# A change to a kernel

A Trainium2 kernel in raw Bass. Each change is traced through the code before it is run; then its result is given, and at the end why.

## The inputs

From the reference program:

~~~python
D_MODEL = 2048
BATCH = 1
SEQ = 512
DEPTH = 1
DEC_BATCH = 8
DEC_SEQ = 4
PAST_LEN = 2048
PAGE_SIZE = 128
D_MIX = D_MODEL
N_GROUPS = 4
D_GROUP = D_MIX // N_GROUPS
HEAD_DIM = 64
N_HEADS_FOX = D_GROUP // HEAD_DIM
N_HEADS_SB = D_GROUP // HEAD_DIM
POOL_WINDOWS = (2, 4, 8, 16)
POOL_MAX = max(POOL_WINDOWS)
POOL_CH = D_GROUP // len(POOL_WINDOWS)
CONV_W = 4
LRU_BLOCKS = 8
LRU_BLOCK_DIM = D_GROUP // LRU_BLOCKS
LRU_C = 8.0
D_FF = 4 * D_MODEL
D_IN = 9 * D_GROUP + N_HEADS_FOX
QBLOCK = 128
FORGET_BIAS = 2.0
EPS = 1e-6
kernel_name = 'hybrid_pool_rglru_fox_stickbreak_step'
~~~

The reference program's inputs, by name, type and shape:

~~~text
x_prompt: float32 [1, 512, 2048]
x_sample: float32 [8, 4, 2048]
cache_fox_kv: float32 [1, 160, 128, 2, 8, 64]
cache_fox_logf: float32 [1, 160, 128, 8]
cache_sb_kv: float32 [1, 160, 128, 2, 8, 64]
state_pool: float32 [1, 8, 15, 512]
state_conv: float32 [1, 8, 3, 512]
state_lru: float32 [1, 8, 512]
page_table: int32 [8, 16]
norm1_g: float32 [1, 2048]
w_in: float32 [1, 2048, 4616]
pool_w: float32 [1, 4, 128, 128]
pool_scale: float32 [1, 512]
conv_w: float32 [1, 4, 512]
conv_b: float32 [1, 512]
lru_wa: float32 [1, 8, 64, 64]
lru_ba: float32 [1, 512]
lru_wx: float32 [1, 8, 64, 64]
lru_bx: float32 [1, 512]
lru_lambda: float32 [1, 512]
fox_bf: float32 [1, 8]
fox_q_g: float32 [1, 64]
fox_k_g: float32 [1, 64]
out_g: float32 [1, 2048]
w_out: float32 [1, 2048, 2048]
norm2_g: float32 [1, 2048]
w_up: float32 [1, 2048, 8192]
w_down: float32 [1, 8192, 2048]
~~~

## The kernel

This version passes the check below. Parts that the changes do not touch are left out, as marked.

~~~python
from contextlib import ExitStack
import numpy as np
import concourse.bass as bass
from concourse import mybir
F32 = mybir.dt.float32
F32R = mybir.dt.float32r
I32 = mybir.dt.int32
ALU = mybir.AluOpType
ACT = mybir.ActivationFunctionType
AX_X = mybir.AxisListType.X
P = 128
D_MODEL, D_GROUP, D_FF = 2048, 512, 8192
SEQ, DEC_BATCH, DEC_SEQ = 512, 8, 4
# ... lines 14 to 19 stand in the diff
HEADS, HEAD_DIM = 8, 64
PAIRS = HEADS // 2
KEYS = PAST + NEW
KT = D_MODEL // P
GT = D_GROUP // P
ROWS = 32
POOL_MAX, CONV_W = 16, 4
LRU_C = 8.0
EPS = 1e-6
MASKED = -1.0e30
CHUNK = 2048
IN_GROUPS, OUT_GROUPS, FF_CHUNKS = 9, 4, 16
C_IN = 1
C_OUT = C_IN + 4 * IN_GROUPS
C_MLP = C_OUT + 4 * OUT_GROUPS
CHUNKS = C_MLP + 8 * FF_CHUNKS
U_POOL, X_LRU, G_LRU, FQ, FK, FV, SQ, SK, SV = range(9)
# ... lines 37 to 58 left out
def build_step(nc, xT, weights, params, consts, dconsts, neg_head, pool_w, lru_w, state_pool,
# ... lines 60 to 62 left out
    BASE = 16512
    A_CONST = BASE
    A_RAW = A_CONST + 8192 + 4096 + 2176
    A_PROJ = A_RAW + 6 * CHUNK * 4
    SLOT = GT * TOK * 4
    A_ACT = A_PROJ + IN_GROUPS * SLOT
    A_END = 229344
    A_KEEP = A_END - 19200
    def at(name, shape, dt, offset):
        return nc.alloc_sbuf_tensor_at(name, shape, dt, offset=offset)
    class Region:
        def __init__(self, start, end):
            self.next, self.end = start, end
        def take(self, name, shape, dt=F32):
            size = int(np.prod(shape[1:])) * 4
            t = at(name, shape, dt, self.next)
            self.next += (size + 31) // 32 * 32
            assert self.next <= self.end, (name, self.next, self.end)
            return t
# ... lines 82 to 84 left out
    logit = r.take("logit", [HEADS, TOK])
# ... lines 86 to 90 left out
    top = r.take("top", [1, P])
    r = Region(A_RAW, A_PROJ)
    w_raw = [r.take(f"w_raw{i}", [P, CHUNK]) for i in range(2)]
# ... lines 94 to 101 stand in the diff
    r = Region(A_ACT, A_KEEP)
    lx = r.take("lx", [P, GT, TOK])
    lr = r.take("lr", [P, GT, TOK])
    li = r.take("li", [P, GT, TOK])
    la = r.take("la", [P, GT, TOK])
    lm = r.take("lm", [P, GT, TOK])
    ext_conv = r.take("ext_conv", [P, GT, DEC_BATCH, CONV_W - 1 + DEC_SEQ])
    seq_a = r.take("seq_a", [P, GT, DEC_BATCH, DEC_SEQ + 1])
    seq_u = r.take("seq_u", [P, GT, DEC_BATCH, DEC_SEQ + 1])
    h0 = r.take("h0", [P, GT, DEC_BATCH])
    last_h = r.take("last_h", [P, GT])
# ... lines 113 to 142 left out
    r = Region(A_PROJ + SV * SLOT, A_PROJ + (SV + 1) * SLOT)
# ... lines 144 to 146 left out
    o_own = r.take("o_own", [P, D_GROUP])
    neg_head_sb = at("neg_head_sb", [HEADS, HEADS * P], F32, A_CONST + 8192)
    d_r = at("d_r", [P, PAGE * 4 + NEW], F32, A_CONST + 8192 + 4096)
# ... lines 150 to 164 stand in the diff
    def dc(name, a=0, n=1):
        return dconst[:, DCONST[name] + a:DCONST[name] + a + n]
    def pcol(name, k=0):
        return par[:, PARAM[name] + k:PARAM[name] + k + 1]
    minus_one = const[0:1, N_CONST - 1:N_CONST]
    def sem(name):
        return ctx.enter_context(nc.semaphore(name))
    consts_in = sem("consts_in")
    x_loaded = [sem(f"x_loaded{i}") for i in range(4)]
    w_loaded = [sem(f"w_loaded{i}") for i in range(2)]
# ... lines 175 to 182 stand in the diff
    rstd = sem("rstd")
    normed = sem("normed")
    a_high = sem("a_high")
    a_low = sem("a_low")
# ... lines 187 to 254 left out
    d_pt = sem("d_pt")
    d_ptsb = sem("d_ptsb")
    d_av = sem("d_av")
# ... lines 258 to 266 stand in the diff
    hid_l = sem("hid_l")
    n_outs = [0]
    class Own:
        def __init__(self, eng, s):
            self.eng, self.s, self.n = eng, s, 0
        def then(self, ins):
            ins.then_inc(self.s, 1)
            self.n += 1
            return self.n
        def wait(self, n=None):
            self.eng.wait_ge(self.s, self.n if n is None else n)
    ENGINES = 5
    def end_stage(eng, n):
        eng.sem_inc(stage_end, 1)
        eng.wait_ge(stage_end, ENGINES * n)
    def load_chunk(sp, c0, i=0, step=0):
        if not (c0 < 2 and step == 0):
            sp.wait_ge(w_low, c0 - 1 + step * i)
        sp.dma_start(w_raw[c0 % 2][:], weights[bass.ds(c0 + step * i, 1)].rearrange("a p n -> (a p) n")
                     ).then_inc(w_loaded[c0 % 2], 16)
    def high_part(act, c0, i=0, step=0):
        act.wait_ge(w_loaded[c0 % 2], 16 * (c0 // 2 + 1) + 8 * step * i)
        if not (c0 < 2 and step == 0):
            act.wait_ge(strips, 4 * (c0 - 1) + 4 * step * i)
        nc.scalar.activation(w_hi[c0 % 2][:], w_raw[c0 % 2][:], ACT.Copy).then_inc(w_high, 1)
    def low_part(dve, c0, i=0, step=0):
# ... lines 293 to 324 stand in the diff
            ready(act, t)
            if t >= t0 + 2:
                act.wait_ge(summed, k - 1)
            elif t0 > 0:
                act.wait_ge(a_low, k - 1)
            nc.scalar.activation(tmp[t % 2][:], src(t), ACT.Square).then_inc(squares, 1)
    def norm_act(act, own, src, jobs, tmp, k0, j0, ready, between=None, squared=False):
# ... lines 332 to 351 stand in the diff
            if t == t0:
                nc.vector.tensor_copy(tmp[2][:], tmp[t % 2][:]).then_inc(summed, 1)
            else:
                dve.wait_ge(summed, k0 + t)
                nc.vector.tensor_tensor(tmp[2][:], tmp[2][:], tmp[t % 2][:], ALU.add).then_inc(summed, 1)
    def norm_dve(dve, src, gain, jobs, tmp, k0, j0, between=None, summed_up=False):
        for j, (t0, n) in enumerate(jobs):
            if not summed_up:
# ... lines 360 to 373 stand in the diff
                nc.vector.scalar_tensor_tensor(out=tmp[t % 2][:], in0=src(t), scalar=gain(t), in1=tmp[3][:],
                                               op0=ALU.mult, op1=ALU.mult).then_inc(normed, 1)
                if t > t0:
                    low(t - 1)
            low(t0 + n - 1)
            dve.wait_ge(a_low, k0 + t0 + n)
    def norm_pe(pe, jobs, tmp, k0, j0):
        for j, (t0, n) in enumerate(jobs):
            pe.wait_ge(summed, k0 + t0 + n)
# ... lines 383 to 389 stand in the diff
    NORMY = [(GT * g, GT) for g in range(4)]
    NORM2 = [(0, KT)]
    y_slot = [Y_POOL, Y_LRU, Y_FOX, Y_SB]
    def y_src(t):
        return proj[:, y_slot[t // GT], t % GT]
    T_OUT = 1 + 4 * IN_GROUPS
    T_MLP = T_OUT + 4 * OUT_GROUPS
    T_LAST = T_MLP + 20 * FF_CHUNKS - 16
    UNITS = 4 * HEADS
    block = ctx.enter_context(nc.Block())
    @block.sync
    def _(sp):
        sp.dma_start(par[:], params).then_inc(consts_in, 16)
        sp.dma_start(const[:], consts).then_inc(consts_in, 16)
        for q in range(4):
# ... lines 405 to 414 stand in the diff
        sp.dma_start(neg_head_sb[:], neg_head).then_inc(signs_in, 16)
        sp.dma_start(pool_w_sb[:], pool_w).then_inc(small_in, 16)
        sp.dma_start(lru_w_sb[:], lru_w).then_inc(small_in, 16)
# ... lines 418 to 420 left out
        sp.dma_start(pool_p, proj[:, U_POOL, :, SEQ - POOL_MAX + 1:SEQ]).then_inc(src_out, 16)
        sp.dma_start(conv_p, proj[:, X_LRU, :, SEQ - CONV_W + 1:SEQ]).then_inc(src_out, 16)
        sp.dma_start(kv_out[3], proj[:, SV]).then_inc(kv_stored, 16)
        sp.dma_start(kv_out[2], proj[:, SK]).then_inc(kv_stored, 16)
        sp.dma_start(kv_out[1], proj[:, FV]).then_inc(kv_stored, 16)
        sp.wait_ge(table_in, 16)
        def load_keys(b, x, cache, first):
            for j in range(4):
                for c in range(4):
# ... lines 430 to 432 left out
                    sp.dma_start(k_ring[:, j, c].rearrange("p h k -> p (h k)"),
                                 cache[bass.ds(page, 1)].rearrange("a p n -> (a p) n")).then_inc(k_loaded[j], 16)
# ... lines 435 to 445 left out
        sp.dma_start(kv_out[0], proj[:, FK]).then_inc(outs, 16)
        sp.wait_ge(new_lf, 1)
        sp.dma_start(logf_out, logit[:]).then_inc(outs, 16)
        n_outs[0] += 2
        sp.wait_ge(lf_rows, 1)
        for b in range(DEC_BATCH):
            r0 = ROWS * (b % 4) + ROWS - HEADS
            k0 = 4 * PAGE + DEC_SEQ * b
            sp.dma_start(decay[r0:r0 + HEADS, b // 4, k0:k0 + DEC_SEQ],
                         logit[:, SEQ + DEC_SEQ * b:SEQ + DEC_SEQ * b + DEC_SEQ]).then_inc(decay_in, 16)
        load_keys(0, 1, sb_k, False)
        with sp.Fori(1, DEC_BATCH) as b:
            load_keys(b, 0, fox_k, False)
            load_keys(b, 1, sb_k, False)
# ... lines 460 to 477 stand in the diff
    @block.gpsimd
    def _(pool):
        own = Own(pool, pool_own)
# ... lines 481 to 486 left out
        nc.gpsimd.tensor_copy(ext_pool[:, :, :, PRE:],
                              proj[:, U_POOL, :, SEQ:].rearrange("p g (b t) -> p g b t", b=DEC_BATCH)
                              ).then_inc(ext_ready, 1)
        for g in range(GT):
# ... lines 491 to 501 left out
            for level in range(g + 1):
# ... lines 503 to 506 left out
                lo = 2 * back - 1
# ... lines 508 to 518 left out
            nc.gpsimd.tensor_tensor(d[:], d[:], u, ALU.subtract).then_inc(pool_diff, 1)
# ... lines 520 to 525 left out
        for j in range(8):
            nc.gpsimd.indirect_dma_start(decay[:, j // 4, PAGE * (j % 4):PAGE * (j % 4) + PAGE], None, logf_cache,
                                         bass.IndirectOffsetOnAxis(ap=idx[:, j:j + 1], axis=0)).then_inc(lf_gather, 16)
        pool.wait_ge(lf_gather, 16 * 9)
        pool.sem_inc(lf_rows, 1)
        pool.wait_ge(pool_diff, GT)
# ... lines 532 to 535 left out
        pool.sem_inc(q_cleared, 1)
        def load_values(b, x, cache, first):
            for c in range(4):
                for j in range(4):
# ... lines 540 to 542 left out
                    pool.dma_start(v_ring[:, c, j], cache[bass.ds(page, 1)].rearrange("a p n -> (a p) n")
# ... lines 544 to 547 left out
        with pool.Fori(1, DEC_BATCH) as b:
            load_values(b, 0, fox_v, False)
            load_values(b, 1, sb_v, False)
        end_stage(pool, 3)
    @block.scalar
    def _(act):
# ... lines 554 to 579 stand in the diff
        own.then(f(e1, lam, ACT.Abs))
        own.wait()
        own.then(f(e1, e1, ACT.Exp, scale=-1.0))
        own.wait()
        f(e1, e1, ACT.Ln, bias=1.0).then_inc(lam_ln, 1)
        act.wait_ge(vecs_ready, 1)
        for n in range(8):
            g, dst = n % 4, (lr, li)[n // 4]
            act.wait_ge(gate_mm, n + 1)
            f(dst[:, g].rearrange("p (h t) -> p h t", h=2), pair_of(n), ACT.Exp, scale=-1.0,
              bias=derived[:, n:n + 1]).then_inc(gate_read, 1)
        act.wait_ge(gates_sig, 1)
        for g in range(GT):
            f(la[:, g], lr[:, g], ACT.Exp, scale=derived[:, 8 + g:9 + g]).then_inc(decay_act, 1)
        for g in range(GT):
            f(lm[:, g], lr[:, g], ACT.Tanh, scale=derived[:, 12 + g:13 + g]).then_inc(decay_act, 1)
# ... lines 596 to 598 left out
        f(li[:], proj[:, G_LRU], ACT.Square).then_inc(gelu_in, 1)
        act.wait_ge(gelu_arg, 2)
        f(li[:], li[:], ACT.Tanh, scale=0.7978845608028654).then_inc(gelu_tanh, 1)
        act.wait_ge(src_out, 32)
        for g in range(GT):
            act.wait_ge(gate_mm, 8 + g + 1)
            f(proj[:, Y_POOL, g].rearrange("p (h t) -> p h t", h=2), pair_of(g), ACT.Copy,
              scale=pcol("pool_scale", g)).then_inc(gate_read, 1)
# ... lines 607 to 612 left out
        own.then(f(lf_e, lf_e, ACT.Exp, scale=-1.0))
        own.wait()
        f(lf_e, lf_e, ACT.Ln, bias=1.0).then_inc(lf_ln, 1)
        act.wait_ge(new_lf, 1)
        def v_store(n):
            act.wait_ge(v_turned, n + 1)
            x, tt = divmod(n, 5)
            if tt < 4:
                f(v_tok[x][:, tt], bank[:, 4 + n % 4], ACT.Copy).then_inc(v_stored, 1)
            else:
                f(v_new[x][:], bank[0:NEW, 4 + n % 4], ACT.Copy).then_inc(v_stored, 1)
        for t in range(8):
            src = proj[:, (FQ, FK)[t // 4], t % 4]
            if t >= 2:
                act.wait_ge(head_sum, t - 1)
            f(sq_tmp[t % 2][:], src, ACT.Square).then_inc(head_sq, 1)
# ... lines 629 to 632 left out
            rs = rs_tmp[t % 2][:].rearrange("p (h t) -> p h t", h=2)
            own.then(f(rs, bank[:, 2 * (t % 2):2 * (t % 2) + 2, 0:HALF], ACT.Ln, scale=1.0 / HEAD_DIM, bias=EPS))
            own.wait()
            f(rs, rs, ACT.Exp, scale=-0.5).then_inc(head_rs, 1)
# ... lines 637 to 639 left out
        def prompt_logs(i):
# ... lines 641 to 647 left out
            f(a, a, ACT.Ln, bias=1.0).then_inc(s_ln, 1)
# ... lines 649 to 655 left out
        def prompt_turned(k):
# ... lines 657 to 660 left out
            f(pts[:, 0:n], bank[:, 2, 0:n], ACT.Copy).then_inc(s_ptsb, 1)
# ... lines 662 to 680 left out
        def seq_logs(u):
# ... lines 682 to 687 left out
            f(d_l[:], d_l[:], ACT.Ln, bias=1.0).then_inc(d_ln, 1)
# ... lines 689 to 691 left out
        def seq_turned(u):
# ... lines 693 to 696 left out
            f(pt_new[:], bank[0:NEW, 7, NEW:NEW + P], ACT.Copy).then_inc(d_ptsb, 1)
        def seq_weight(u):
            act.wait_ge(d_shift, u + 1)
            if u % 2 == 0:
                f(dstat[:, 8:9], bank[:, 6, 200:201], ACT.Exp, bias=dstat[:, 3:4]).then_inc(d_weight, 1)
            else:
                f(dstat[:, 8:9], bank[:, 6, 200:201], ACT.Exp, scale=-1.0).then_inc(d_weight, 1)
        for i in range(UNITS + 1):
# ... lines 705 to 720 left out
                    seq_weights(u)
                prompt_weights(i)
            if i >= 1:
# ... lines 724 to 798 stand in the diff
        v.tensor_copy(ext_conv[:, :, :, PRE:], proj[:, X_LRU, :, SEQ:].rearrange("p g (b t) -> p g b t", b=DEC_BATCH)
                      ).then_inc(ext_ready, 1)
        own.then(v.tensor_scalar(derived[:, 0:8], par[:, PARAM["ba"]:PARAM["ba"] + 8], -1.0, None, ALU.mult))
        own.then(v.tensor_scalar(derived[:, 20:21], pcol("fox_q"), HEAD_DIM ** -0.5, None, ALU.mult))
        own.then(v.tensor_scalar(derived[:, 8:12], par[:, PARAM["lam"]:PARAM["lam"] + 4], -1.0, 0.0, ALU.mult, ALU.max))
        own.wait()
        dve.wait_ge(lam_ln, 1)
        own.then(v.tensor_tensor(derived[:, 8:12], derived[:, 8:12], derived[:, 16:20], ALU.add))
        own.wait()
        own.then(v.tensor_scalar(derived[:, 12:16], derived[:, 8:12], LRU_C, None, ALU.mult))
        own.wait()
        v.tensor_scalar(derived[:, 8:12], derived[:, 8:12], -LRU_C, None, ALU.mult).then_inc(vecs_ready, 1)
# ... lines 811 to 831 left out
        for e in (lr, li):
            own.then(v.tensor_scalar(e[:], e[:], 1.0, None, ALU.add))
            own.wait()
            ins = v.reciprocal(e[:], e[:])
            if e is lr:
                own.then(ins)
        ins.then_inc(gates_sig, 1)
        dve.wait_ge(gates_sig, 1)
        dve.wait_ge(conv_ready, 2 * GT)
# ... lines 841 to 850 left out
        v.tensor_tensor(lm[:], lm[:], li[:], ALU.mult).then_inc(gelu_arg, 1)
# ... lines 852 to 860 left out
        def row(t):
# ... lines 862 to 873 left out
        own.then(v.scalar_tensor_tensor(out=li[:], in0=li[:], scalar=1.0, in1=gate, op0=ALU.add, op1=ALU.mult))
        own.wait()
        dve.wait_ge(src_out, 32)
        own.then(v.scalar_tensor_tensor(out=proj[:, Y_LRU], in0=li[:], scalar=0.5, in1=lx[:], op0=ALU.mult, op1=ALU.mult))
# ... lines 878 to 898 left out
        for x in range(2):
            for h in range(2):
                o = HEAD_DIM * h
                for a in range(PAIRS):
                    src = proj[o:o + HEAD_DIM, (FQ, SQ)[x], a, SEQ:].rearrange("p (b t) -> p b t", b=DEC_BATCH)
# ... lines 904 to 962 left out
        def seq_sums(u):
# ... lines 964 to 973 left out
            v.tensor_tensor(d_p[:, SEQ:], bank[:, 7, 0:NEW], d_r[:, SEQ:], ALU.subtract).then_inc(d_diff, 1)
# ... lines 975 to 980 left out
        def seq_part(u):
            dve.wait_ge(d_weight, u + 1)
            own.wait()
            v.tensor_tensor(dstat[:, 7:8], dstat[:, 6:7], dstat[:, 8:9], ALU.mult).then_inc(d_part, 1)
# ... lines 985 to 997 left out
        def seq_own(u):
            dve.wait_ge(d_av, 4 * u + 4)
            v.tensor_tensor(o_own[:], bank[:, 6], dc("own_head", 0, D_GROUP), ALU.mult).then_inc(d_own, 1)
# ... lines 1001 to 1028 left out
                seq_total(u)
            if odd:
                seq_scale(u)
        dve.wait_ge(f_y, UNITS)
# ... lines 1033 to 1087 stand in the diff
            down(C_MLP + 8, T_MLP + 8, i, 16)
            up(C_MLP + 12, T_MLP + 24, 8, 0, i, 16)
# ... lines 1090 to 1117 stand in the diff
        for n in range(12):
            g = n % 4
            if n >= 4:
                pe.wait_ge(gate_read, n - 3)
# ... lines 1122 to 1127 left out
            for h in range(2):
                ins = mm(pair_of(n)[:, h], w, x[:, h * HALF:h * HALF + HALF], start=True, stop=True)
            ins.then_inc(gate_mm, 1)
        pe.wait_ge(gate_mm, 12)
        end_stage(pe, 2)
        def turn_values(n):
# ... lines 1134 to 1136 left out
            rows = P if tt < 4 else NEW
            for ft in range(GT):
                ins = nc.tensor.transpose(bank[0:rows, 4 + n % 4, P * ft:P * ft + P],
                                          proj[:, (FV, SV)[x], ft, P * tt:P * tt + rows], ident)
            ins.then_inc(v_turned, 1)
        for t in range(8):
# ... lines 1143 to 1146 left out
            for h in range(2):
                ins = mm(bank[:, 2 * (t % 2) + h, 0:HALF], same_head, sq_tmp[t % 2][:, h * HALF:h * HALF + HALF],
                         start=True, stop=True)
            ins.then_inc(head_sum, 1)
# ... lines 1151 to 1155 left out
        mm(bank[:, 7, 0:2], dc("before", 0, P), decay[:, :, 4 * PAGE - 1], start=True, stop=True).then_inc(decay_carry, 1)
# ... lines 1157 to 1174 left out
        def turn(k, x):
# ... lines 1176 to 1180 left out
            src, n = (pf, ps)[x][k % 2], k % 4 + 1
            for j in range(n):
                ins = nc.tensor.transpose(bank[:, 2, P * j:P * j + P], src[:, P * j:P * j + P], ident)
            ins.then_inc((f_pt, s_pt)[x], 1)
        def weigh(k, x):
# ... lines 1186 to 1193 left out
            for j in range(q + 1):
                ins = mm(bank[o:o + HEAD_DIM, 3, P * x:P * x + P], v_tok[x][:, j, HEAD_DIM * h:HEAD_DIM * h + HEAD_DIM],
                         (ptf, pts)[x][:, P * j:P * j + P], start=(j == 0), stop=(j == q))
            ins.then_inc((f_av, s_av)[x], 1)
        def seq_scores(u):
# ... lines 1199 to 1207 left out
            if x == 0:
                rows = slice(ROWS * s, ROWS * s + ROWS)
# ... lines 1210 to 1215 left out
            for a in range(PAIRS):
                for j in range(4):
                    ins = mm(bank[ROWS * j:ROWS * j + ROWS, 4], q_pad[x][:, b, a], k_ring[:, j, :, a],
                             start=(x == 1 and a == 0), stop=(a == 3))
            ins.then_inc(d_score, 1)
# ... lines 1221 to 1227 left out
        def seq_shift(u):
            if u >= 1:
                pe.wait_ge(d_own, u)
            if u % 2 == 0:
                pe.wait_ge(d_top, u // 2 + 1)
                mm(bank[:, 6, 200:201], top[:], minus_one, start=True, stop=True).then_inc(d_shift, 1)
            else:
                pe.wait_ge(d_diff, u // 2 + 1)
                mm(bank[:, 6, 200:201], dc("after", 0, P), d_r[:, 0:1], start=True, stop=True).then_inc(d_shift, 1)
# ... lines 1237 to 1241 left out
        def seq_sum(u):
            pe.wait_ge(d_part, u // 2 + 1)
            mm(bank[:, 6, 202:203], dc("same_row", 0, P), dstat[:, 7:8], start=True, stop=True).then_inc(d_total, 1)
        def seq_weigh(u):
# ... lines 1246 to 1248 left out
            for c in range(4):
# ... lines 1250 to 1252 left out
                for j in range(4):
                    ins = mm(bank[ROWS * j:ROWS * j + ROWS, 6], pt_t[:, c, ROWS * j:ROWS * j + ROWS], v_ring[:, c, j],
                             start=(c == 0), stop=(c == 3))
                ins.then_inc(d_av, 1)
        def seq_combine(u):
            pe.wait_ge(d_own, u + 1)
            pe.wait_ge(d_scale, u + 1)
            for a in range(PAIRS):
                ins = mm(bank[:, 5, DEC_SEQ * a:DEC_SEQ * a + DEC_SEQ], o_own[:, P * a:P * a + P], dstat[:, 12:16],
                         start=True, stop=True)
            ins.then_inc(d_comb, 1)
        for i in range(UNITS + 1):
# ... lines 1265 to 1284 left out
            if odd:
                if u % 2 == 0:
                    seq_sum(u)
# ... lines 1288 to 1312 stand in the diff
            up(C_MLP + 12, T_MLP + 24, i, 16)
            down(C_MLP + 16, T_MLP + 28, 4, 1, i, 16)
        up(CHUNKS - 12, T_LAST - 20)
        down(CHUNKS - 8, T_LAST - 16, 56, 0)
        down(CHUNKS - 4, T_LAST, 60, 1)
    ctx.close()
def constants():
# ... lines 1320 to 1328 left out
    _, g, t = np.indices((P, GT, POOL_MAX))
# ... lines 1330 to 1336 left out
    row, b, k = np.indices((P, DEC_BATCH, NEW))
# ... lines 1338 to 1341 left out
    row, c_ = np.indices((P, D_GROUP))
# ... lines 1343 to 1349 left out
    row, t = np.indices((P, DEC_SEQ))
    put_d("query", (row % DEC_SEQ == t).astype(np.float32))
    return c, d, neg_head
def kernel(**inputs):
    from concourse import bacc
    from concourse.bass_utils import run_bass_kernel_spmd
    a = {k: np.asarray(v) for k, v in inputs.items()}
    def feature_major(x, lead):
# ... lines 1358 to 1378 stand in the diff
    pad[:HEADS, 0] = a["fox_bf"][0]
    head_row = (np.arange(P) % HEADS).astype(np.float32)[:, None]
    params = np.concatenate([
        cols(a["norm1_g"][0]), cols(a["norm2_g"][0]), cols(a["out_g"][0]), cols(a["pool_scale"][0]),
        cols(a["conv_w"][0]), cols(a["conv_b"][0]), cols(a["lru_ba"][0]), cols(a["lru_bx"][0]),
        cols(a["lru_lambda"][0]), np.tile(a["fox_q_g"][0], 2)[:, None], np.tile(a["fox_k_g"][0], 2)[:, None],
        pad, head_row], axis=1)
    assert params.shape == (P, N_PARAM)
    def block_diagonal(w):
        out = np.zeros((P, GT, P), np.float32)
# ... lines 1389 to 1439 left out
~~~

## The check

Each version is built for the chip and then run in the instruction-level simulator with its race detector on. The run must end, and the outputs must be finite and agree with the reference within bounds. A version can fail by a data race, a semaphore race, a deadlock, NaN or inf, wrong values, a read of memory that it has not written, or a refusal by the build. The simulator fills memory that was never written with NaN and refuses most reads of bytes that still belong to an earlier tile. The race detector takes semaphore waits and drains, with what follows from them, as order. Queue order serves between TensorE's matmuls and transposes, except in the row-tile case below; on another engine it does not order a compute instruction's write after an earlier compute instruction's read, whatever the distance. It also counts as data races, when nothing orders them, two engines on one PSUM bank and 32-partition quadrant, reads included; two matmuls from different row tiles of one tiling mode into one bank and quadrant; and two Pool instructions in which different Q7 cores both read or both write the same 16 partitions, the cores being counted from each operand's start partition. A wait on an engine's compute instruction covers its earlier compute instructions. Most reads of SBUF or PSUM bytes last written under another tensor's name are refused, padding included.

## Change 1, to the kernel above

~~~diff
--- before.py
+++ after.py
@@ -14,6 +14,9 @@
 NEW = DEC_BATCH * DEC_SEQ
 TOK = SEQ + NEW
 HALF = TOK // 2
+EXTRA = 92
+THIRD = HALF - EXTRA
+SPAN = HALF + EXTRA
 PAGE, PAST = 128, 2048
 PAGES = PAST // PAGE
 POOL_PAGES = 160
@@ -94,8 +97,7 @@
     w_hi = [r.take(f"w_hi{i}", [P, CHUNK], F32R) for i in range(2)]
     w_lo = [r.take(f"w_lo{i}", [P, CHUNK], F32R) for i in range(2)]
     proj = at("proj", [P, IN_GROUPS, GT, TOK], F32, A_PROJ)
-    act_hi = at("act_hi", [P, KT, TOK], F32R, A_ACT)
-    act_lo = at("act_lo", [P, KT, TOK], F32R, A_ACT + KT * TOK * 4)
+    x_act = at("x_act", [P, KT, 2 * TOK], F32R, A_ACT)
     x_in = at("x_in", [P, KT, TOK], F32, A_PROJ + 5 * SLOT)
     r = Region(A_PROJ, A_PROJ + SLOT)
     n1_tmp = [r.take(f"n1_tmp{i}", [P, TOK]) for i in range(4)]
@@ -150,15 +152,26 @@
     r = Region(A_PROJ + G_LRU * SLOT, A_PROJ + (G_LRU + 1) * SLOT)
     sq_tmp = [r.take(f"sq_tmp{i}", [P, TOK]) for i in range(2)]
     rs_tmp = [r.take(f"rs_tmp{i}", [P, TOK]) for i in range(2)]
-    hid_hi = at("hid_hi", [P, 2, GT, TOK], F32R, A_PROJ)
-    hid_lo = at("hid_lo", [P, 2, GT, TOK], F32R, A_PROJ + 2 * SLOT)
+    hid = at("hid", [P, 2, GT, 2 * TOK], F32R, A_PROJ)
     x_res = at("x_res", [P, KT, TOK], F32, A_PROJ + 4 * SLOT)
     r = Region(A_PROJ + 8 * SLOT, A_ACT)
     n2_tmp = [r.take(f"n2_tmp{i}", [P, TOK]) for i in range(4)]
+    r = Region(A_CONST + 8192, A_RAW)
+    sum_tmp = [r.take(f"sum_tmp{i}", [P, TOK]) for i in range(2)]
     bank = ctx.enter_context(nc.psum_tensor("bank", [P, 8, 512], F32))
     def pair_of(n):
         q = n % 4
         return bank[:, 2 * q:2 * q + 2, 0:HALF]
+    def halves(x):
+        return x.rearrange("p (h t) -> p h t", h=2)
+    def high_of(row):
+        return halves(row[:, 0:2 * SPAN])[:, :, 0:HALF]
+    def low_a(row):
+        return halves(row[:, 0:2 * SPAN])[:, :, HALF:SPAN]
+    def low_b(row):
+        return halves(row[:, 2 * SPAN:])
+    def tile_of(n):
+        return 3 * (n % 2)
     def cc(name, a=0, n=1):
         return const[:, CONST[name] + a:CONST[name] + a + n]
     ident, ones, same_head = cc("ident", 0, P), cc("ones", 0, P), cc("same_head", 0, P)
@@ -175,8 +188,9 @@
     w_high = sem("w_high")
     w_low = sem("w_low")
     strips = sem("strips")
-    evac_a = sem("evac_a")
-    evac_b = sem("evac_b")
+    evac = sem("evac")
+    extra = sem("extra")
+    added = sem("added")
     squares = sem("squares")
     summed = sem("summed")
     sums_out = sem("sums_out")
@@ -258,9 +272,6 @@
     d_own = sem("d_own")
     d_comb = sem("d_comb")
     d_y = sem("d_y")
-    again_in = sem("again_in")
-    again_high = sem("again_high")
-    again_low = sem("again_low")
     xr_in = sem("xr_in")
     sq_in = sem("sq_in")
     hid_h = sem("hid_h")
@@ -293,32 +304,55 @@
         dve.wait_ge(w_high, c0 + 1 + step * i)
         nc.vector.tensor_tensor(w_lo[c0 % 2][:], w_raw[c0 % 2][:], w_hi[c0 % 2][:].bitcast(F32),
                                 ALU.subtract).then_inc(w_low, 1)
-    def multiply(pe, c0, rhs_hi, rhs_lo, first, last, i=0, step=0, tile0=None, split=None):
-        if split:
-            pe.wait_ge(a_low, split)
+    def products(base, hi, lo, row, begin, end):
+        spans = [(0, 0, SPAN), (1, SPAN, SPAN), (2, 2 * SPAN, 2 * THIRD)]
+        def high():
+            for b, t, n in spans:
+                ins = nc.tensor.matmul(bank[:, base + b, 0:n], hi, row[:, t:t + n], start=begin, stop=end)
+            return ins
+        def low():
+            for b, t, _ in spans[:2]:
+                ins = nc.tensor.matmul(bank[:, base + b, 0:HALF], lo, row[:, t:t + HALF], start=False, stop=False)
+            return ins
+        if begin:
+            high()
+            return low()
+        low()
+        return high()
+    def multiply_tile(pe, c0, n, per=0, i=0, step=0, split=None):
         pe.wait_ge(w_low, c0 + 1 + step * i)
-        hi = w_hi[c0 % 2][:].rearrange("p (k n) -> p k n", k=4)
-        lo = w_lo[c0 % 2][:].rearrange("p (k n) -> p k n", k=4)
+        hi = w_hi[c0 % 2][:].rearrange("p (k n) -> p k n", k=KT)
+        lo = w_lo[c0 % 2][:].rearrange("p (k n) -> p k n", k=KT)
+        pe.wait_ge(evac, n + 1 + per * i)
+        for k in range(KT):
+            if split is not None:
+                pe.wait_ge(a_low, split + k + 1)
+            ins = products(tile_of(n), hi[:, k], lo[:, k], x_act[:, k], k == 0, k == KT - 1)
+            if k % 4 == 3:
+                ins.then_inc(strips, 1)
+    def multiply_down(pe, c0, n, per, slot, i=0, step=0):
+        pe.wait_ge(w_low, c0 + 1 + step * i)
+        hi = w_hi[c0 % 2][:].rearrange("p (k n) -> p k n", k=GT)
+        lo = w_lo[c0 % 2][:].rearrange("p (k n) -> p k n", k=GT)
         for m in range(4):
-            n, per = tile0
-            n += m
-            out = pair_of(n)
-            if first:
-                pe.wait_ge(evac_a, n + 1 + per * i)
-                pe.wait_ge(evac_b, n + 1 + per * i)
-            for k in range(4):
-                cols = slice(m * P, m * P + P)
-                begin, end = first and k == 0, last and k == 3
-                for h in range(2):
-                    t = slice(h * HALF, h * HALF + HALF)
-                    nc.tensor.matmul(out[:, h], hi[:, k, cols], rhs_hi[:, k, t], start=begin, stop=False)
-                for h in range(2):
-                    t = slice(h * HALF, h * HALF + HALF)
-                    nc.tensor.matmul(out[:, h], hi[:, k, cols], rhs_lo[:, k, t], start=False, stop=False)
-                for h in range(2):
-                    t = slice(h * HALF, h * HALF + HALF)
-                    ins = nc.tensor.matmul(out[:, h], lo[:, k, cols], rhs_hi[:, k, t], start=False, stop=end)
+            pe.wait_ge(evac, n + m + 1 + per * i)
+            cols = slice(m * P, m * P + P)
+            for k in range(GT):
+                ins = products(tile_of(n + m), hi[:, k, cols], lo[:, k, cols], hid[:, slot, k], k == 0, k == GT - 1)
             ins.then_inc(strips, 1)
+    def copy_extra(act, out, n, done, rows=P):
+        act.wait_ge(strips, done)
+        b = tile_of(n)
+        nc.scalar.activation(out[:, :, 0:EXTRA], bank[0:rows, b:b + 2, HALF:SPAN], ACT.Copy)
+        nc.scalar.activation(out[:, :, EXTRA:], halves(bank[0:rows, b + 2, 0:2 * THIRD]), ACT.Copy).then_inc(extra, 1)
+    def sum_tile(dve, out, n, per=0, i=0, rows=P):
+        b = tile_of(n)
+        dve.wait_ge(extra, n + 1 + per * i)
+        nc.vector.tensor_tensor(out, out, bank[0:rows, b:b + 2, 0:HALF], ALU.add).then_inc(evac, 1)
+    def low_parts(row, src, s):
+        x, hi = halves(src), high_of(row).bitcast(F32)
+        nc.vector.tensor_tensor(low_a(row), x[:, :, 0:EXTRA], hi[:, :, 0:EXTRA], ALU.subtract)
+        nc.vector.tensor_tensor(low_b(row), x[:, :, EXTRA:], hi[:, :, EXTRA:], ALU.subtract).then_inc(s, 1)
     def square_tiles(act, src, t0, tiles, tmp, k0, ready):
         for t in tiles:
             k = k0 + t
@@ -332,20 +366,20 @@
         for j, (t0, n) in enumerate(jobs):
             if not squared:
                 square_tiles(act, src, t0, range(t0, t0 + n), tmp, k0, ready)
-            if between:
+            if between and j == len(jobs) - 1:
                 between()
             act.wait_ge(sums_out, j0 + j + 1)
             if t0 > 0:
                 act.wait_ge(normed, k0 + t0)
             rs = tmp[3][:].rearrange("p (h t) -> p h t", h=2)
-            nc.scalar.activation(rs, bank[:, 0:2, 0:HALF], ACT.Ln, scale=1.0 / (n * P), bias=EPS
+            nc.scalar.activation(rs, bank[:, 6:8, 0:HALF], ACT.Ln, scale=1.0 / (n * P), bias=EPS
                                  ).then_inc(own.s, 1)
             own.n += 1
             own.wait()
             nc.scalar.activation(rs, rs, ACT.Exp, scale=-0.5).then_inc(rstd, 1)
             for t in range(t0, t0 + n):
                 act.wait_ge(normed, k0 + t + 1)
-                nc.scalar.activation(act_hi[:, t], tmp[t % 2][:], ACT.Copy).then_inc(a_high, 1)
+                nc.scalar.activation(high_of(x_act[:, t]), halves(tmp[t % 2][:]), ACT.Copy).then_inc(a_high, 1)
     def sum_tiles(dve, t0, tiles, tmp, k0):
         for t in tiles:
             dve.wait_ge(squares, k0 + t + 1)
@@ -360,14 +394,13 @@
                 if j > 0:
                     dve.wait_ge(sums_out, j0 + j)
                 sum_tiles(dve, t0, range(t0, t0 + n), tmp, k0)
-            if between:
+            if between and j == len(jobs) - 1:
                 between()
             dve.wait_ge(rstd, j0 + j + 1)
             dve.wait_ge(summed, k0 + t0 + n)
             def low(t):
                 dve.wait_ge(a_high, k0 + t + 1)
-                nc.vector.tensor_tensor(act_lo[:, t], tmp[t % 2][:], act_hi[:, t].bitcast(F32),
-                                        ALU.subtract).then_inc(a_low, 1)
+                low_parts(x_act[:, t], tmp[t % 2][:], a_low)
             for t in range(t0, t0 + n):
                 if t >= t0 + 2:
                     dve.wait_ge(a_low, k0 + t - 1)
@@ -383,7 +416,7 @@
             if j0 + j > 0:
                 pe.wait_ge(rstd, j0 + j)
             for h in range(2):
-                ins = nc.tensor.matmul(bank[:, h, 0:HALF], ones, tmp[2][:, h * HALF:h * HALF + HALF],
+                ins = nc.tensor.matmul(bank[:, 6 + h, 0:HALF], ones, tmp[2][:, h * HALF:h * HALF + HALF],
                                        start=True, stop=True)
             ins.then_inc(sums_out, 1)
     NORM1 = [(0, KT)]
@@ -405,10 +438,10 @@
             sp.dma_start(x_in[:, 4 * q:4 * q + 4], xT[:, 4 * q:4 * q + 4]).then_inc(x_loaded[q], 16)
         load_chunk(sp, 0)
         load_chunk(sp, 1)
-        with sp.Fori(0, (C_OUT - 1) // 2) as i:
+        with sp.Fori(0, (C_OUT - 3) // 2) as i:
             load_chunk(sp, 2, i, 2)
             load_chunk(sp, 3, i, 2)
-        load_chunk(sp, C_OUT + 1)
+        load_chunk(sp, C_OUT - 1)
         end_stage(sp, 1)
         sp.dma_start(ids[:], page_ids).then_inc(table_in, 16)
         sp.dma_start(dconst[:], dconsts).then_inc(signs_in, 16)
@@ -460,18 +493,15 @@
         sp.wait_ge(kv_stored, 16 * 3)
         sp.wait_ge(outs, 16 * n_outs[0])
         end_stage(sp, 3)
-        for c in (C_OUT, C_OUT + 1):
-            sp.dma_start(w_raw[c % 2][:], weights[c:c + 1].rearrange("a p n -> (a p) n")).then_inc(again_in, 16)
+        load_chunk(sp, C_OUT)
+        load_chunk(sp, C_OUT + 1)
         for q in range(4):
             sp.dma_start(x_res[:, 4 * q:4 * q + 4], xT[:, 4 * q:4 * q + 4]).then_inc(xr_in, 16)
-        sp.wait_ge(again_low, 2)
         with sp.Fori(0, (CHUNKS - C_OUT - 2) // 2) as i:
             load_chunk(sp, C_OUT + 2, i, 2)
             load_chunk(sp, C_OUT + 3, i, 2)
-        if (CHUNKS - C_OUT) % 2:
-            load_chunk(sp, CHUNKS - 1)
         for q in range(4):
-            sp.wait_ge(evac_b, 4 + T_LAST + 4 * (q + 1))
+            sp.wait_ge(added, KT * (FF_CHUNKS + 1) - KT + 4 * (q + 1))
             sp.dma_start(y_out[:, 4 * q:4 * q + 4], x_res[:, 4 * q:4 * q + 4]).then_inc(outs, 16)
             n_outs[0] += 1
         sp.wait_ge(outs, 16 * n_outs[0])
@@ -554,26 +584,19 @@
         own = Own(act, act_own)
         def f(out, in_, func, **kw):
             return nc.scalar.activation(out, in_, func, **kw)
-        act.sem_inc(evac_a, 4)
         act.wait_ge(consts_in, 32)
         def first_parts():
             high_part(act, 0)
-            high_part(act, 1)
         norm_act(act, own, lambda t: x_in[:, t], NORM1, n1_tmp, 0, 0,
                  lambda e, t: e.wait_ge(x_loaded[t // 4], 16), first_parts)
-        act.wait_ge(strips, 4)
-        f(logit[:, 0:HALF], bank[0:HEADS, 0, 0:HALF], ACT.Copy).then_inc(evac_a, 1)
-        high_part(act, 2)
-        with act.Fori(0, IN_GROUPS) as g:
-            for j in range(4):
-                if j == 3:
-                    for m in range(4):
-                        act.wait_ge(strips, 4 * (C_IN + 3) + m + 1 + 16 * g)
-                        f(proj[:, bass.ds(g, 1), m, 0:HALF].rearrange("p a t -> p (a t)"), pair_of(1 + m)[:, 0], ACT.Copy
-                          ).then_inc(evac_a, 1)
-                high_part(act, C_IN + j + 2, g, 4)
-        act.wait_ge(evac_a, 4 + T_OUT)
-        act.wait_ge(w_high, C_OUT + 2)
+        for c in range(C_OUT):
+            if c + 1 < C_OUT:
+                high_part(act, c + 1)
+            if c == 0:
+                copy_extra(act, halves(logit[:]), 0, 4, HEADS)
+            else:
+                copy_extra(act, halves(proj[:, (c - 1) // 4, (c - 1) % 4]), c, 4 * c + 4)
+        act.wait_ge(w_high, C_OUT)
         end_stage(act, 1)
         e1 = derived[:, 16:20]
         lam = par[:, PARAM["lam"]:PARAM["lam"] + 4]
@@ -724,75 +747,66 @@
                 prompt_out(i - 1)
         act.wait_ge(s_y, UNITS)
         end_stage(act, 3)
-        act.wait_ge(again_in, 2 * 16)
-        for c in (C_OUT, C_OUT + 1):
-            f(w_hi[c % 2][:], w_raw[c % 2][:], ACT.Copy).then_inc(again_high, 1)
-        norm_act(act, own, y_src, NORMY, n2_tmp, KT, 1, lambda e, t: None)
-        for g in range(OUT_GROUPS):
+        norm_act(act, own, y_src, NORMY, n2_tmp, KT, 1, lambda e, t: None, lambda: high_part(act, C_OUT))
+        for t in range(KT):
+            high_part(act, C_OUT + t + 1)
+            if t >= 2:
+                act.wait_ge(added, t - 1)
+            copy_extra(act, halves(sum_tmp[(T_OUT + t) % 2][:]), T_OUT + t, 4 * (C_OUT + t) + 4)
+            square_tiles(act, lambda t: x_res[:, t], 0, range(t, t + 1), n2_tmp, 2 * KT,
+                         lambda e, t: e.wait_ge(added, t + 1))
+        norm_act(act, own, lambda t: x_res[:, t], NORM2, n2_tmp, 2 * KT, 5, None, squared=True)
+        def up(c0, t0, h0_, slot, k0, i=0, step=0):
+            hp = step // 2
+            def high(j):
+                act.wait_ge(sq_in, h0_ + j + 1 + hp * i)
+                f(high_of(hid[:, slot, j]), halves(n2_tmp[2 + j % 2][:]), ACT.Copy).then_inc(hid_h, 1)
             for j in range(4):
-                high_part(act, C_OUT + 4 * g + j + 2)
-            square_tiles(act, lambda t: x_res[:, t], 0, range(4 * g, 4 * g + 4), n2_tmp, 2 * KT,
-                         lambda e, t: e.wait_ge(evac_b, 4 + T_OUT + t + 1))
-        norm_act(act, own, lambda t: x_res[:, t], NORM2, n2_tmp, 2 * KT, 5, None, squared=True)
-        def up(c0, t0, h0_, slot, i=0, step=0):
-            per = 20 * step // 8
-            hp = step // 2
+                high_part(act, c0 + j + 1, i, step)
+                if j >= 1:
+                    high(j - 1)
+                if j < 2:
+                    act.wait_ge(added, k0 - 1 + j + 2 * step * i)
+                else:
+                    act.wait_ge(sq_in, h0_ + j - 1 + hp * i)
+                copy_extra(act, halves(sum_tmp[(t0 + j) % 2][:]), t0 + j, 4 * (c0 + j) + 4 + 4 * step * i)
+            high(3)
+        def down(c0, t0, k0, i=0, step=0, last=False):
+            per_k = 2 * step
             for j in range(4):
-                if j == 3:
-                    def relu(m):
-                        act.wait_ge(strips, 4 * (c0 + 3) + m + 1 + 4 * step * i)
-                        if not (h0_ + m < 2 and step == 0):
-                            act.wait_ge(sq_in, h0_ + m - 1 + hp * i)
-                        r2 = n2_tmp[m % 2][:].rearrange("p (h t) -> p h t", h=2)
-                        out = pair_of(t0 + m)
-                        f(r2[:, 0], out[:, 0], ACT.Relu).then_inc(evac_a, 1)
-                        f(r2[:, 1], out[:, 1], ACT.Relu).then_inc(evac_b, 1)
-                    def high(m):
-                        act.wait_ge(sq_in, h0_ + m + 1 + hp * i)
-                        f(hid_hi[:, slot, m], n2_tmp[2 + m % 2][:], ACT.Copy).then_inc(hid_h, 1)
-                    relu(0)
-                    for m in range(1, 4):
-                        relu(m)
-                        high(m - 1)
-                    high(3)
-                if not (c0 + j + 2 >= CHUNKS and step == 0):
-                    high_part(act, c0 + j + 2, i, step)
-        def down(c0, i=0, step=0):
-            for j in range(4):
-                if not (c0 + j + 2 >= CHUNKS and step == 0):
-                    high_part(act, c0 + j + 2, i, step)
-        up(C_MLP, T_MLP, 0, 0)
+                if not (last and j == 3):
+                    high_part(act, c0 + j + 1, i, step)
+                for m in range(4):
+                    n, k = t0 + 4 * j + m, k0 + 4 * j + m
+                    if 4 * j + m >= 2:
+                        act.wait_ge(added, k - 1 + per_k * i)
+                    copy_extra(act, halves(sum_tmp[n % 2][:]), n, 4 * (c0 + j) + m + 1 + 4 * step * i)
+        up(C_MLP, T_MLP, 0, 0, KT)
         with act.Fori(0, FF_CHUNKS // 2 - 1) as i:
-            up(C_MLP + 4, T_MLP + 4, 4, 1, i, 16)
-            down(C_MLP + 8, i, 16)
-            up(C_MLP + 12, T_MLP + 24, 8, 0, i, 16)
-            down(C_MLP + 16, i, 16)
-        up(CHUNKS - 12, T_LAST - 20, 60, 1)
-        down(CHUNKS - 8)
-        down(CHUNKS - 4)
+            up(C_MLP + 4, T_MLP + 4, 4, 1, KT, i, 16)
+            down(C_MLP + 8, T_MLP + 8, KT, i, 16)
+            up(C_MLP + 12, T_MLP + 24, 8, 0, 2 * KT, i, 16)
+            down(C_MLP + 16, T_MLP + 28, 2 * KT, i, 16)
+        up(CHUNKS - 12, T_LAST - 20, 60, 1, KT * (FF_CHUNKS - 1))
+        down(CHUNKS - 8, T_LAST - 16, KT * (FF_CHUNKS - 1))
+        down(CHUNKS - 4, T_LAST, KT * FF_CHUNKS, last=True)
     @block.vector
     def _(dve):
         own = Own(dve, dve_own)
         v = nc.vector
-        dve.sem_inc(evac_b, 4)
+        dve.sem_inc(evac, 2)
         dve.wait_ge(consts_in, 32)
         def first_parts():
             low_part(dve, 0)
-            low_part(dve, 1)
         norm_dve(dve, lambda t: x_in[:, t], lambda t: pcol("norm1", t), NORM1, n1_tmp, 0, 0, first_parts)
-        dve.wait_ge(strips, 4)
-        v.tensor_copy(logit[:, HALF:], bank[0:HEADS, 1, 0:HALF]).then_inc(evac_b, 1)
-        low_part(dve, 2)
-        with dve.Fori(0, IN_GROUPS) as g:
-            for j in range(4):
-                if j == 3:
-                    for m in range(4):
-                        dve.wait_ge(strips, 4 * (C_IN + 3) + m + 1 + 16 * g)
-                        v.tensor_copy(proj[:, bass.ds(g, 1), m, HALF:].rearrange("p a t -> p (a t)"), pair_of(1 + m)[:, 1]
-                                      ).then_inc(evac_b, 1)
-                low_part(dve, C_IN + j + 2, g, 4)
-        dve.wait_ge(evac_b, 4 + T_OUT)
-        dve.wait_ge(w_low, C_OUT + 2)
+        for c in range(C_OUT):
+            if c + 1 < C_OUT:
+                low_part(dve, c + 1)
+            if c == 0:
+                sum_tile(dve, halves(logit[:]), 0, rows=HEADS)
+            else:
+                sum_tile(dve, halves(proj[:, (c - 1) // 4, (c - 1) % 4]), c)
+        dve.wait_ge(evac, 2 + C_OUT)
         end_stage(dve, 1)
         PRE = CONV_W - 1
         dve.wait_ge(small_in, 16 * 5)
@@ -1033,55 +1047,45 @@
         dve.wait_ge(d_y, 16)
         own.wait()
         end_stage(dve, 3)
-        for c in (C_OUT, C_OUT + 1):
-            dve.wait_ge(again_high, c - C_OUT + 1)
-            v.tensor_tensor(w_lo[c % 2][:], w_raw[c % 2][:], w_hi[c % 2][:].bitcast(F32), ALU.subtract
-                            ).then_inc(again_low, 1)
-        norm_dve(dve, y_src, lambda t: pcol("out_g", t), NORMY, n2_tmp, KT, 1)
-        def add_to_x(c0, t0, first_tile, i=0, step=0):
-            for m in range(4):
-                n = t0 + m
-                x = x_res[:, first_tile + m]
-                dve.wait_ge(strips, 4 * c0 + m + 1 + 4 * step * i)
-                dve.wait_ge(evac_b, n + 1 + step * 40 // 16 * i)
-                for h, free in enumerate((evac_a, evac_b)):
-                    t = slice(h * HALF, h * HALF + HALF)
-                    v.tensor_tensor(x[:, t], x[:, t], pair_of(n)[:, h], ALU.add).then_inc(free, 1)
+        norm_dve(dve, y_src, lambda t: pcol("out_g", t), NORMY, n2_tmp, KT, 1, lambda: low_part(dve, C_OUT))
+        def add_to_x(t, n, per=0, i=0):
+            dve.wait_ge(evac, 2 + n + 1 + per * i)
+            v.tensor_tensor(x_res[:, t], x_res[:, t], sum_tmp[n % 2][:], ALU.add).then_inc(added, 1)
         dve.wait_ge(xr_in, 64)
-        for g in range(OUT_GROUPS):
-            c = C_OUT + 4 * g
-            for j in range(4):
-                if j == 3:
-                    add_to_x(c + 3, T_OUT + 4 * g, 4 * g)
-                low_part(dve, c + j + 2)
-            sum_tiles(dve, 0, range(4 * g, 4 * g + 4), n2_tmp, 2 * KT)
+        for t in range(KT):
+            c, n = C_OUT + t, T_OUT + t
+            low_part(dve, c + 1)
+            sum_tile(dve, halves(sum_tmp[n % 2][:]), n)
+            add_to_x(t, n)
+            sum_tiles(dve, 0, range(t, t + 1), n2_tmp, 2 * KT)
         norm_dve(dve, lambda t: x_res[:, t], lambda t: pcol("norm2", t), NORM2, n2_tmp, 2 * KT, 5, summed_up=True)
         def up(c0, t0, h0_, slot, i=0, step=0):
             hp, per = step // 2, step * 40 // 16
+            def low(j):
+                dve.wait_ge(hid_h, h0_ + j + 1 + hp * i)
+                low_parts(hid[:, slot, j], n2_tmp[2 + j % 2][:], hid_l)
             for j in range(4):
-                if j == 3:
-                    def square(m):
-                        dve.wait_ge(evac_b, 4 + t0 + m + 1 + per * i)
-                        if not (h0_ + m < 2 and step == 0):
-                            dve.wait_ge(hid_l, h0_ + m - 1 + hp * i)
-                        v.tensor_tensor(n2_tmp[2 + m % 2][:], n2_tmp[m % 2][:], n2_tmp[m % 2][:], ALU.mult
-                                        ).then_inc(sq_in, 1)
-                    def low(m):
-                        dve.wait_ge(hid_h, h0_ + m + 1 + hp * i)
-                        v.tensor_tensor(hid_lo[:, slot, m], n2_tmp[2 + m % 2][:], hid_hi[:, slot, m].bitcast(F32),
-                                        ALU.subtract).then_inc(hid_l, 1)
-                    square(0)
-                    for m in range(1, 4):
-                        square(m)
-                        low(m - 1)
-                    low(3)
-                if not (c0 + j + 2 >= CHUNKS and step == 0):
-                    low_part(dve, c0 + j + 2, i, step)
-        def down(c0, t0, i=0, step=0):
+                n = t0 + j
+                low_part(dve, c0 + j + 1, i, step)
+                if j >= 1:
+                    low(j - 1)
+                sum_tile(dve, halves(sum_tmp[n % 2][:]), n, per, i)
+                dve.wait_ge(evac, 2 + n + 1 + per * i)
+                if not (h0_ + j < 2 and step == 0):
+                    dve.wait_ge(hid_l, h0_ + j - 1 + hp * i)
+                s = sum_tmp[n % 2][:]
+                v.scalar_tensor_tensor(out=n2_tmp[2 + j % 2][:], in0=s, scalar=0.0, in1=s, op0=ALU.max, op1=ALU.mult
+                                       ).then_inc(sq_in, 1)
+            low(3)
+        def down(c0, t0, i=0, step=0, last=False):
+            per = step * 40 // 16
             for j in range(4):
-                add_to_x(c0 + j, t0 + 4 * j, 4 * j, i, step)
-                if not (c0 + j + 2 >= CHUNKS and step == 0):
-                    low_part(dve, c0 + j + 2, i, step)
+                for m in range(4):
+                    n = t0 + 4 * j + m
+                    sum_tile(dve, halves(sum_tmp[n % 2][:]), n, per, i)
+                    if m == 0 and not (last and j == 3):
+                        low_part(dve, c0 + j + 1, i, step)
+                    add_to_x(4 * j + m, n, per, i)
         up(C_MLP, T_MLP, 0, 0)
         with dve.Fori(0, FF_CHUNKS // 2 - 1) as i:
             up(C_MLP + 4, T_MLP + 4, 4, 1, i, 16)
@@ -1090,28 +1094,14 @@
             down(C_MLP + 16, T_MLP + 28, i, 16)
         up(CHUNKS - 12, T_LAST - 20, 60, 1)
         down(CHUNKS - 8, T_LAST - 16)
-        down(CHUNKS - 4, T_LAST)
+        down(CHUNKS - 4, T_LAST, last=True)
     @block.tensor
     def _(pe):
         mm = nc.tensor.matmul
         pe.wait_ge(consts_in, 32)
         norm_pe(pe, NORM1, n1_tmp, 0, 0)
-        pe.wait_ge(w_low, 1)
-        hi = w_hi[0][:].rearrange("p (k n) -> p k n", k=KT)
-        lo = w_lo[0][:].rearrange("p (k n) -> p k n", k=KT)
-        for k in range(KT):
-            pe.wait_ge(a_low, k + 1)
-            for w, a in ((hi, act_hi), (hi, act_lo), (lo, act_hi)):
-                for h in range(2):
-                    last = k == KT - 1 and w is lo
-                    ins = mm(bank[:, h, 0:HALF], w[:, k], a[:, k, h * HALF:h * HALF + HALF],
-                             start=(k == 0 and w is hi and a is act_hi), stop=last)
-            if k % 4 == 3:
-                ins.then_inc(strips, 1)
-        with pe.Fori(0, IN_GROUPS) as g:
-            for j in range(4):
-                multiply(pe, C_IN + j, act_hi[:, 4 * j:4 * j + 4], act_lo[:, 4 * j:4 * j + 4], j == 0, j == 3,
-                         g, 4, (1, 4))
+        for c in range(C_OUT):
+            multiply_tile(pe, c, c, split=0 if c == 0 else None)
         pe.wait_ge(strips, 4 * C_OUT)
         end_stage(pe, 1)
         pe.wait_ge(small_in, 16 * 5)
@@ -1288,25 +1278,18 @@
                 seq_weigh(u)
         pe.wait_ge(s_av, UNITS)
         end_stage(pe, 3)
-        pe.wait_ge(again_low, 2)
         norm_pe(pe, NORMY, n2_tmp, KT, 1)
-        pe.wait_ge(rstd, 5)
-        for g in range(OUT_GROUPS):
+        for t in range(KT):
+            multiply_tile(pe, C_OUT + t, T_OUT + t, split=KT if t == 0 else None)
+        norm_pe(pe, NORM2, n2_tmp, 2 * KT, 5)
+        def up(c0, t0, i=0, step=0, split=None):
             for j in range(4):
-                multiply(pe, C_OUT + 4 * g + j, act_hi[:, 4 * j:4 * j + 4], act_lo[:, 4 * j:4 * j + 4], j == 0, j == 3,
-                         tile0=(T_OUT + 4 * g, 0), split=KT + 4 * (j + 1))
-        norm_pe(pe, NORM2, n2_tmp, 2 * KT, 5)
-        pe.wait_ge(rstd, 6)
-        def up(c0, t0, i=0, step=0):
-            for j in range(4):
-                multiply(pe, c0 + j, act_hi[:, 4 * j:4 * j + 4], act_lo[:, 4 * j:4 * j + 4], j == 0, j == 3,
-                         i, step, (t0, step * 40 // 16), split=2 * KT + 4 * (j + 1))
+                multiply_tile(pe, c0 + j, t0 + j, step * 40 // 16, i, step, split if j == 0 else None)
         def down(c0, t0, h0_, slot, i=0, step=0):
             pe.wait_ge(hid_l, h0_ + 4 + step // 2 * i)
             for j in range(4):
-                multiply(pe, c0 + j, hid_hi[:, slot], hid_lo[:, slot], True, True, i, step,
-                         (t0 + 4 * j, step * 40 // 16))
-        up(C_MLP, T_MLP)
+                multiply_down(pe, c0 + j, t0 + 4 * j, step * 40 // 16, slot, i, step)
+        up(C_MLP, T_MLP, split=2 * KT)
         with pe.Fori(0, FF_CHUNKS // 2 - 1) as i:
             up(C_MLP + 4, T_MLP + 4, i, 16)
             down(C_MLP + 8, T_MLP + 8, 0, 0, i, 16)
@@ -1358,21 +1341,20 @@
         x = np.moveaxis(x, -1, 0)
         return np.ascontiguousarray(np.swapaxes(x.reshape((-1, P) + x.shape[1:]), 0, 1))
     x = np.concatenate([a["x_prompt"].reshape(SEQ, D_MODEL), a["x_sample"].reshape(NEW, D_MODEL)])
-    def tiles(w, n):
+    def tiles(w):
         r, c = w.shape
-        return w.reshape(r // 512, 4, P, c // n, n).transpose(3, 0, 2, 1, 4).reshape(c // n, r // 512, P, 4 * n)
+        return w.reshape(r // P, P, c // P, P).transpose(2, 1, 0, 3).reshape(c // P, P, -1)
     w_in = a["w_in"][0]
     n_log = 6 * D_GROUP
-    logits = w_in[:, n_log:n_log + P].reshape(KT, P, P).transpose(1, 0, 2).reshape(1, P, CHUNK)
+    logits = tiles(w_in[:, n_log:n_log + P])
     heads = np.concatenate([w_in[:, :n_log], w_in[:, n_log + HEADS:]], axis=1)
-    up = tiles(a["w_up"][0], 512)
-    down = tiles(a["w_down"][0], 512).transpose(1, 0, 2, 3)
+    up = tiles(a["w_up"][0]).reshape(FF_CHUNKS, 4, P, CHUNK)
+    down = a["w_down"][0].reshape(FF_CHUNKS, 4, P, 4, 512).transpose(0, 3, 2, 1, 4).reshape(FF_CHUNKS, 4, P, CHUNK)
     mlp = [up[0]]
     for f in range(FF_CHUNKS - 1):
         mlp += [up[f + 1], down[f]]
     mlp.append(down[FF_CHUNKS - 1])
-    weights = np.concatenate([logits, tiles(heads, 512).reshape(-1, P, CHUNK),
-                              tiles(a["w_out"][0], 512).reshape(-1, P, CHUNK)] + mlp)
+    weights = np.concatenate([logits, tiles(heads), tiles(a["w_out"][0])] + mlp)
     def cols(v):
         return v.reshape(-1, P).T
     pad = np.zeros((P, 1), np.float32)
~~~

### Trace

1. The hunks, in order.
- Constants: HALF = 272, EXTRA = 92, THIRD = 180, SPAN = 364.
- `act_hi`/`act_lo` become `x_act` [P, 16, 1088] at A_ACT.
- `hid_hi`/`hid_lo` become `hid`; new `sum_tmp[0..1]` at A_CONST + 8192; view helpers; `tile_of(n)` gives bank 0 or 3.
- `evac_a`/`evac_b` become `evac`, `extra`, `added`; the three `again_*` semaphores go.
- `multiply` becomes `products`, `multiply_tile`, `multiply_down`; new `copy_extra`, `sum_tile`, `low_parts`.
- Norm helpers: `between` only in the last job, sums in banks 6 and 7, writes into `x_act`.
- SP: new load counts; stores wait on `added`.
- ACT, DVE, PE: stage 1, the out projection, `up` and `down` are rewritten per tile.
- Host: one chunk per output tile for in, out and up weights.

2. Shapes and space. 2·364 + 2·180 = 1088 = 2·TOK, so the three spans fill a row. Widths 364, 364 and 360 fit a bank of 512. `x_act` has the bytes of the old pair. `hid` is 2·4·1088·4 = 34816 bytes, four slots, ending where `x_res` starts. `sum_tmp` takes 4352 of 6272 bytes, over `neg_head_sb` and `d_r`; `copy_extra` first writes it after `end_stage(act, 3)` and fills columns 0:92 and 92:272 of both halves before any read.

3. Arithmetic. `start=begin` is set only on the high matmuls at k = 0, one per bank; the low matmuls add into 0:HALF of banks b and b+1. `copy_extra` gathers hi·lo, `sum_tile` adds hi·hi + lo·hi. `max(s, 0)·s` is the squared relu. `tiles` gives [tile, p, k, n], read with `k=KT`; `down` gives [f, j, p, k, 512], read with `k=GT`. `sum_tile` has one PSUM input. The values follow the old sum.

4. Weight ring. C_OUT = 37, C_MLP = 53, CHUNKS = 181. Stage 1 loads 0, 1, then 17 trips for 2..35, then 36. After stage 3: 37, 38, then 71 trips for 39..180. `high_part(act, 37)` waits `w_loaded[1]` ≥ 16·19, and chunks 1, 3, …, 37 are 19 loads. Chunk 38 waits 16·20 on the even ring, also matching. Each chunk gives 4 `strips`, so `4 * (c0 - 1)` still means chunk c0−2 is finished. `last=True` skips chunk 181. The removed `again_low` wait on PE is replaced by `pe.wait_ge(w_low, 38)` in `multiply_tile`.

5. PSUM banks. `evac` starts at 2. Tile n waits `evac` ≥ n+1, that is, `sum_tile` up to n−2: tile 2 waits 3 (tile 0), tile 36 waits 37 (tile 34), tile 372 waits 373 (tile 370). Could ACT and DVE read one bank together? `dve.wait_ge(extra, n + 1 + per * i)` follows ACT's second copy, which covers the first. `per` = 40 is even, so parity holds over trips. The removed `rstd` waits guarded banks 0 and 1; the sums now use 6 and 7, which `norm_pe` guards with `pe.wait_ge(rstd, j0 + j)`.

6. Stage 1. Tile 1 writes `proj[:, 0, 0]` over `n1_tmp0` after `strips` ≥ 8; chunk 0 waited `a_low` ≥ 16, after the last reads of the norm buffers and `x_in`. A cycle? ACT `high_part(c+1)` needs chunk c−1; PE chunk c needs `w_low` ≥ c+1 and tile c−2 summed, both earlier on DVE. `dve.wait_ge(evac, 39)` covers `low_part(36)` and, through `extra`, ACT's last copy.

7. Out projection. Tile t reuses the `sum_tmp` slot read by `add_to_x(t-2)`; `act.wait_ge(added, t - 1)` orders it (t = 2: 1; t = 15: 14). `square_tiles` reads `x_res[:, t]` after `added` ≥ t+1. NORM2 rewrites `x_act` after `summed` of all 16 tiles, each behind `evac` and so behind the matmuls that read it.

8. `up`. After trip count i, `added` = 16 + 32i. First `up` in the loop, j = 0, 1: waits 15 + 32i and 16 + 32i, the last two adds. Second `up`: 31 + 32i, 32 + 32i. Final `up`: 239, 240, with 16 + 32·7 = 240. For j ≥ 2, `sq_in` ≥ h0_+j−1 covers the square of j−2. The total is 272 = 16·17, which meets SP's last wait 256 + 16. `n2_tmp[2 + j % 2]` is rewritten after `hid_l` ≥ h0_+j−1.

9. `down` after an `up`. ACT skips the `added` wait when `4 * j + m < 2`. The slots were last read by the squares j = 2, 3 of the preceding `up`, and ACT's `high(3)` waited `sq_in` ≥ h0_+4 just before. Closed for both loop calls and for `down(CHUNKS - 8, …)`.

10. `down` after a `down`. `down(CHUNKS - 4, T_LAST, …, last=True)` follows `down(CHUNKS - 8, T_LAST - 16, …)` directly. T_LAST = 357, c0 = 177. Tile 357 writes `sum_tmp[1]`, last read by `add_to_x` of tile 355; tile 358 writes `sum_tmp[0]`, last read by that of tile 356. What orders the write of 357 after the read of 355?
- The `added` wait is skipped (4j+m = 0).
- `high_part(act, 178)` waits `strips` ≥ 708 (tile 356 multiplied, behind `evac` ≥ 357, `sum_tile` 354) and a load behind `w_low` ≥ 177, `low_part(176)`, issued after `sum_tile` 349.
- `copy_extra` waits `strips` ≥ 709. PE had waited `evac` ≥ 358 (`sum_tile` 355), `w_low` ≥ 178 (`low_part(177)`, after `sum_tile` 353) and `hid_l` ≥ 64 (the last `up`).
On DVE the order is `sum_tile(355)`, `add_to_x(355)`, `sum_tile(356)`, `add_to_x(356)`. A wait on `sum_tile` 355 covers earlier instructions, not the add after it. For tile 358, `evac` ≥ 359 reaches `sum_tile` 356 but not `add_to_x(356)`. No chain through `added` ≥ 255 or 256 reaches ACT before these two copies, so ACT's writes into `sum_tmp` are unordered with DVE's reads.

11. Remaining places. Repeated adds to one `x_res[:, t]` in the last `down`: tile 357 waits `extra` ≥ 358, behind ACT's wait `added` ≥ 254 at tile 356, which covers the add to `x_res[:, 0]` (number 241). `hid` slots are rewritten after `sq_in`, behind matmuls that come after the `down` of that slot in PE order. Lines 37–58, with the Y slots, are left out. On limits for float32r matmul widths and offsets the Trainium skill does not say.

12. Weighing. Counts of loads, `strips`, `evac`, `extra` and `added` agree with their waits, so no deadlock is expected, and space and operands look legal. The one fault found is in step 10: the missing order between `add_to_x` of tiles 355 and 356 and `copy_extra` of tiles 357 and 358 on `sum_tmp`. A whole tile of matmuls probably separates them in time, so values may come out right, but no semaphore orders them on any schedule. The forecast is a data race reported at the start of the last `down`.

Verdict before the run: it fails with a data race (chance of passing: 4 in 100).

### Result

The version failed with a data race.

~~~text
RaceCondition: Single-core race (core 0)
WRITE(sum_tmp1_132) without proper synchronization with prior op READ(sum_tmp1_132) which is DVE instruction #1696, but this WRITE is only synchronized with DVE instructions through #1695.
Prior Instruction I-6698 : DVE TensorTensor wait:S[evac]>=358 out=[dt.float32@x_res_126_set+7616:[[8704, 128], [1, 544]]] in=[dt.float32@x_res_126_set+7616:[[8704, 128], [1, 544]], dt.float32@sum_tmp1_132_set:[[544, 128], [1, 544]]] op=AluOpType.add  update:S[added]++1
Current Instruction I-4439 : ACT Activation wait:S[strips]>=709 out=[dt.float32@sum_tmp1_132_set:[[544, 128], [272, 2], [1, 92]]] in=[dt.float32@bank_set+1808:[[4096, 128], [512, 2], [1, 92]], 0, 1, 0] func=ActivationFunctionType.Copy 
~~~

## Why change 1 failed

Another version passed the same check. Against the failing version:

~~~diff
--- before.py
+++ after.py
@@ -778,8 +778,7 @@
                     high_part(act, c0 + j + 1, i, step)
                 for m in range(4):
                     n, k = t0 + 4 * j + m, k0 + 4 * j + m
-                    if 4 * j + m >= 2:
-                        act.wait_ge(added, k - 1 + per_k * i)
+                    act.wait_ge(added, k - 1 + per_k * i)
                     copy_extra(act, halves(sum_tmp[n % 2][:]), n, 4 * (c0 + j) + m + 1 + 4 * step * i)
         up(C_MLP, T_MLP, 0, 0, KT)
         with act.Fori(0, FF_CHUNKS // 2 - 1) as i:
~~~

ACT's `down` skips its `added` wait under `if 4 * j + m >= 2:`. That is safe after an `up`, whose `high(3)` waits on `sq_in`. The last call, `down(CHUNKS - 4, T_LAST, KT * FF_CHUNKS, last=True)`, follows another `down`.

With T_LAST = 357 and c0 = 177, `copy_extra` (I-4439) waits only `strips>=709` = 4·177 + 1 and writes `sum_tmp[1]`. I-6698 is `add_to_x` of tile 355: `evac>=358` = 2 + 355 + 1, offset 7616 = 14·544. PE started tile 357 after `evac` ≥ 358, which likely is #1695, `sum_tile` 355; the add follows it. The rule, from the check as stated and the message: a wait on a compute instruction covers it and earlier compute instructions on its engine, never later ones.

The repair makes `act.wait_ge(added, k - 1 + per_k * i)` unconditional. With k = 256 it waits for 255, the increment of that very add: a cure. The same gap at tile 358 (add of 356, count 256) is closed too. The passing kernel had no `sum_tmp`; its adds read PSUM and released it themselves.

The Trainium skill, "Trainium Architecture — The Big Picture", calls unsynchronized access by two engines a real hazard. Twenty matmuls precede the write, so damage on a chip depends on timing (not run).

The trace in hindsight. Step 10 decided it: it named the skipped `added` wait, tile 357 against the add of tile 355, `sum_tmp[1]`, `strips` ≥ 709 and `evac` ≥ 358, as the message bears out; the `evac` ≥ 358 of step 10 is PE's wait, and the message shows the same count as the add's own wait. One remark is too wide: step 11 says the skill is silent on float32r matmul widths, but the Trainium skill, "TensorE: Matmul & The Clock Gate", caps the moving operand at 128×512 for every dtype, and widths 364 and 360 stay under that cap.

Step 11 left two doubts, the left-out Y slot lines and float32r matmul widths. The build accepted the kernel and the repaired version passed with both unchanged, which settles them for the build and simulator only. Step 12's "probably separates them in time" was a guess; the run stopped at the race, so values were not shown. The second gap, tile 358 against the add of 356, was not reported and is absent from the passing version.

To carry over. When a helper skips a buffer-reuse wait for its first tiles because its predecessor's waits cover them, list every call site, prologue and epilogue included, and check which routine runs just before each. A wait on the instruction ahead of the buffer's last reader does not cover that reader.
